# A change to a kernel

A Trainium2 kernel in Tile. Each change is traced through the code before it is run; then its result is given, and at the end why.

## The inputs

From the reference program:

~~~python
D_MODEL = 1024
BATCH = 1
SEQ = 2048
DEPTH = 1
D_MIX = 2 * D_MODEL
D_ATT = D_MIX // 2
ATT_HEAD_DIM = 64
ATT_HEADS = D_ATT // ATT_HEAD_DIM
ATT_STEPS = 128
DILATIONS = (1, 4, 16)
D_SSM = D_MIX - D_ATT
SSM_HEAD_DIM = 64
SSM_HEADS = D_SSM // SSM_HEAD_DIM
SSM_GROUPS = 2
SSM_STATE = 128
CONV_WIDTH = 4
CHUNK = 128
D_CONV = D_SSM + 2 * SSM_GROUPS * SSM_STATE
D_IN_PROJ = 4 * D_ATT + D_SSM + D_CONV + SSM_HEADS
SPLITS = (D_ATT, 2 * D_ATT, 3 * D_ATT, 4 * D_ATT, 4 * D_ATT + D_SSM, 4 * D_ATT + D_SSM + D_CONV)
NORM_EPS = 1e-5
kernel_name = 'hybrid_dilated_attn_ssd_block'
_drawn_inputs = setup_inputs
def setup_inputs(seed: int = 0) -> dict:
    key = jax.random.key(seed)
    ks = jax.random.split(key, 14)
    beta = (8.0 * DEPTH) ** -0.25
    f32 = jnp.float32
    x = jax.random.normal(ks[0], (BATCH, SEQ, D_MODEL), f32)
    col_scale = np.ones((D_IN_PROJ,), np.float32)
    col_scale[2 * D_ATT:3 * D_ATT] = beta
    col_scale[4 * D_ATT + D_SSM:4 * D_ATT + 2 * D_SSM] = beta
    w_in = jax.random.normal(ks[1], (DEPTH, D_MODEL, D_IN_PROJ), f32) * (D_MODEL ** -0.5) * jnp.asarray(col_scale)
    conv_w = jax.random.normal(ks[2], (DEPTH, CONV_WIDTH, D_CONV), f32) * (CONV_WIDTH ** -0.5)
    conv_b = 0.02 * jax.random.normal(ks[3], (DEPTH, D_CONV), f32)
    dt0 = jnp.exp(jax.random.uniform(ks[4], (DEPTH, SSM_HEADS), f32, math.log(1e-3), math.log(1e-1)))
    dt_bias = dt0 + jnp.log(-jnp.expm1(-dt0))
    a_log = jnp.log(jax.random.uniform(ks[5], (DEPTH, SSM_HEADS), f32, 1.0, 16.0))
    d_skip = 1.0 + 0.1 * jax.random.normal(ks[6], (DEPTH, SSM_HEADS), f32)
    att_norm_g = 1.0 + 0.1 * jax.random.normal(ks[7], (DEPTH, D_ATT), f32)
    ssm_norm_g = 1.0 + 0.1 * jax.random.normal(ks[8], (DEPTH, D_SSM), f32)
    w_out = jax.random.normal(ks[9], (DEPTH, D_MIX, D_MODEL), f32) * (D_MIX ** -0.5) * beta
    ln_g = 1.0 + 0.1 * jax.random.normal(ks[10], (DEPTH, D_MODEL), f32)
    ln_b = 0.02 * jax.random.normal(ks[11], (DEPTH, D_MODEL), f32)
    return {'x': x, 'w_in': w_in, 'conv_w': conv_w, 'conv_b': conv_b, 'dt_bias': dt_bias,
            'a_log': a_log, 'd_skip': d_skip, 'att_norm_g': att_norm_g, 'ssm_norm_g': ssm_norm_g,
            'w_out': w_out, 'ln_g': ln_g, 'ln_b': ln_b}
def setup_inputs(seed=0):
    import zlib
    import numpy as np
    out = dict(_drawn_inputs(seed))
    spreads = {}
    factors = {'conv_b': 3.806, 'ln_b': 2.849, 'd_skip': 2.683}
    for name, (base, spread) in spreads.items():
        noise = np.random.default_rng([zlib.crc32(name.encode()), seed]).standard_normal(out[name].shape)
        drawn = base * np.exp(spread * noise) if base else spread * noise
        out[name] = __import__('jax').numpy.asarray(drawn.astype(out[name].dtype))
    for name, factor in factors.items():
        out[name] = (out[name] * factor).astype(out[name].dtype)
    return out
~~~

## The kernel

This version passes the check below. Parts that the changes do not touch are left out, as marked.

~~~python
from contextlib import ExitStack
import numpy as np
import concourse.bass as bass
import concourse.tile as tile
from concourse import mybir
from concourse._compat import with_exitstack
F32 = mybir.dt.float32
F32R = mybir.dt.float32r
AF = mybir.ActivationFunctionType
OP = mybir.AluOpType
PSUM = bass.MemoryType.PSUM
DRAM = bass.MemoryType.DRAM
S = 2048
D = 1024
NR = 16
NJ = 128
# ... lines 17 to 22 left out
def hybrid_layer(ctx, tc, xb, xc, w52, wv, wdt, convw, convb, dtb, alog, dskp, gcol, wout,
# ... lines 24 to 53 left out
    nc.gpsimd.memset(epst, EPS)
    gc = consts.tile([128, 16], F32, name="gc")
    LEFT = ("B11", "T1", "B21", "T2", "B22", "T4", "T3")
    with ExitStack() as c1:
        pp = c1.enter_context(tc.tile_pool(name="pp", bufs=5, space=PSUM))
        ss = c1.enter_context(tc.tile_pool(name="ss", bufs=3, space=PSUM))
        tp = c1.enter_context(tc.tile_pool(name="tp", bufs=1, reuse_waits="tile"))
        T = {}
        def home(nm, x, dt=F32R):
            return tp.tile([128, 4, 512], dt, name=f"T{nm}{x}")
        wp = c1.enter_context(tc.tile_pool(name="wp", bufs=1, reuse_waits="tile"))
        ev = c1.enter_context(tc.tile_pool(name="ev", bufs=6, reuse_waits="tile"))
        late = c1.enter_context(tc.tile_pool(name="late", bufs=1))
        sd, H = None, None
        later, count = {}, [0]
        def after(n, f):
            later.setdefault(count[0] + n, []).append(f)
        def flush():
            while later.get(count[0]):
                later[count[0]].pop(0)()
            count[0] += 1
# ... lines 75 to 96 stand in the diff
                    if "X" in (o, a, b):
                        x, y, z = [v if n == "X" else v[:, 0] for n, v in ((o, x), (a, y), (b, z))]
                    nc.vector.tensor_tensor(x, y, z, op=OP.subtract)
            def split(self, nm, src, ks):
                if ks[0] == 0:
                    T[nm] = [home(nm, x) for x in "hl"]
                for s in self.cut(ks, (src,)):
                    h, l, r = T[nm][0][:, s], T[nm][1][:, s], self.at(src, s)
                    if src == "X":
                        h, l = h[:, 0], l[:, 0]
                    nc.scalar.copy(h, r)
                    nc.vector.tensor_tensor(l, r, h.bitcast(F32), op=OP.subtract)
# ... lines 109 to 119 stand in the diff
                if place:
                    getattr(self, f)(*a, ks, place)
                else:
                    getattr(self, f)(*a, ks)
        def column_load(q, ct0, ct1, queue, part=False):
            def load(nm, ct, h):
                q[nm] = wp.tile([128, 4, 128], F32, name="wr", bufs=7)
                queue.dma_start(q[nm], w52[ct][:, 4 * h:4 * h + 4, :])
            def first():
                if not part:
                    q["S1"] = wp.tile([128, 4, 128], F32, name="wr", bufs=7)
# ... lines 131 to 147 stand in the diff
            def __getitem__(self, i):
                if i not in self.t:
                    if self.wide:
                        self.t[i] = wp.tile([128, 2, 4, 256], F32R, name="w", bufs=3)
                    elif i == 4:
                        self.t[i] = wp.tile([128, 2, 4, 128], F32R, name="w4")
                    else:
                        j, x = (i // 2, i % 2) if i < 4 else (2, i - 5)
                        if j not in self.two:
                            self.two[j] = wp.tile([128, 2, 2, 4, 128], F32R, name="w", bufs=3)
                        self.t[i] = self.two[j][:, x]
                return self.t[i]
# ... lines 160 to 173 stand in the diff
            def third():
                tt("A12", "A12", "A11")
                two(3, "A11")
            return two, [lambda: two(0, "A11"), sums, lambda: two(1, "S1"), lambda: two(2, "A12"),
                         lambda: tt("A11", "S1", "A11"), third,
                         lambda: two(4, "A12"), lambda: two(5, "A22"), lambda: two(6, "A21")]
        def column_reload(W, u, q):
            def step(i):
                t = W[i]
                if i in SUMS:
                    nc.gpsimd.dma_start(t.rearrange("p a k c -> p (a k c)"), d_wc[u, i])
                else:
                    nm = {0: "A11", 2: "A12", 5: "A22"}[i]
                    nc.scalar.copy(t[:, 0], q[nm])
                    nc.gpsimd.tensor_tensor(t[:, 1], q[nm], t[:, 0].bitcast(F32), op=OP.subtract)
            return [lambda i=i: step(i) for i in range(7)]
        def wide_reload(W, s):
            def step(i):
                nc.gpsimd.dma_start(W[i].rearrange("p a k c -> p (a k c)"), d_wv[s, i])
            return [lambda i=i: step(i) for i in range(7)]
        def keep(ps):
            e = ev.tile([128, 512], F32, name="ev")
            nc.scalar.copy(e, ps)
            return e
        def products(W, fin, to=None):
            def mm(ps, i, start=True):
                w, (th, tl) = W[i], T[LEFT[i]]
                for k in range(4):
                    nc.tensor.matmul(ps, w[:, 0, k], th[:, k], start=start and k == 0, stop=False,
                                     skip_group_check=not start)
                    nc.tensor.matmul(ps, w[:, 0, k], tl[:, k], start=False, stop=False,
                                     skip_group_check=not start)
                    nc.tensor.matmul(ps, w[:, 1, k], th[:, k], start=False, stop=(k == 3),
                                     skip_group_check=not start)
            def put(ci, q, a, e, op=OP.add):
                if to:
                    v = lambda x: x.rearrange("p (s j) -> p s j", j=NJ)
                    nc.vector.tensor_tensor(to(ci, q), v(a), v(e), op=op)
                else:
                    nc.vector.tensor_tensor(e, a, e, op=op)
                after(1, lambda: fin(ci, q, e))
            pa, pd, pc, pb = [pp.tile([128, 512], F32, name="pp") for _ in range(4)]
            mm(pa, 0)
            p1 = keep(pa)
            flush()
            mm(pc, 1)
            p5 = keep(pc)
            flush()
            mm(pb, 2)
            put(0, 0, pb, p1)
            flush()
            mm(pa, 3, False)
            u2 = keep(pa)
            flush()
            mm(pc, 4, False)
            put(0, 1, pc, u2)
            flush()
            mm(pd, 5)
            p4 = keep(pd)
            flush()
            mm(pa, 6, False)
            put(1, 1, pa, p5)
            put(1, 0, pa, p4, OP.subtract)
            flush()
        def wide_products(W, fin, ramp=False):
            def mm(ps, i, start=True):
                w, (th, tl) = W[i], T[LEFT[i]]
                order = [(r, k) for r in range(4) for k in range(4)]
                if ramp and i < 4:
                    order.sort(key=lambda x: x[1])
                for r, k in order:
                    o, t = ps[r // 2][:, 256 * (r % 2):256 * (r % 2) + 256], slice(r * NJ, r * NJ + NJ)
                    for j in range(3):
# ... lines 247 to 252 stand in the diff
                    after(1, lambda b=b: fin(ci, q, b, e[b]))
# ... lines 254 to 269 stand in the diff
            mm(pc, 4, False)
            put(0, 1, pc, u2)
            flush()
            pd = [ss.tile([128, 512], F32, name="ss") for _ in range(2)]
            mm(pd, 5)
            p4 = both(pd)
            flush()
            mm(pa, 6, False)
            put(1, 1, pa, p5)
            put(1, 0, pa, p4, OP.subtract)
            flush()
        def fin_v(s, p):
            def f(ci, q, b, e):
                for x in range(2):
                    nc.sync.dma_start(dap(d_v[0], 4 * (8 * p + 4 * q + 2 * b + x) * D + 512 * s + 256 * ci,
                                          [[64 * D, 32], [D, 4], [1, 256]]), e[:, 256 * x:256 * x + 256])
            return f
        def steps_of(p, pool):
            raw = pool.tile([128, 8, 16], F32, name="wd")
            nc.sync.dma_start(raw, wdt)
            wd = pool.tile([128, 8, 32], F32R, name="wdr")
            got = []
            def halves():
# ... lines 293 to 309 stand in the diff
                    for r in range(4):
                        nc.tensor.transpose(ps[:, 128 * x + 32 * r:128 * x + 32 * r + 32],
                                            e[0:32, r * NJ:r * NJ + NJ], ident[0:32, 0:32])
                y = pool.tile([128, 3, 4, 32], F32, name="dt4")
                nc.scalar.copy(y, ps[:, 0:384].rearrange("p (x r c) -> p x r c", x=3, r=4))
                add = lambda o, a, b: nc.vector.tensor_tensor(o, a, b, op=OP.add)
                z = y[:, :, :, 0:16]
                add(z, z, y[:, :, :, 16:32])
                add(z[:, 2], z[:, 2], z[:, 0])
                nc.sync.dma_start(d_dt[:, 8 * p:8 * p + 8].rearrange("p (x r) c -> p x r c", x=2), z[:, 1:3])
            return halves, sums, turn
        def split_w(e, hf, raw, t):
            g = gc[:, e:e + 1]
            nc.scalar.activation(t[:, 0], raw, AF.Copy, scale=g)
            nc.vector.scalar_tensor_tensor(t[:, 1], raw, g, t[:, 0].bitcast(F32), op0=OP.mult, op1=OP.subtract)
            after(2, lambda: nc.gpsimd.dma_start(d_wo[e][:, :, hf * 512:hf * 512 + 512], t.bitcast(F32)))
        def wout_load(pool, j):
            e, hf = j // 2, j % 2
            raw = pool.tile([128, 512], F32, name="woraw", bufs=3)
            nc.scalar.dma_start(raw, wout[e * 128:e * 128 + 128, hf * 512:hf * 512 + 512])
            after(3, lambda: split_w(e, hf, raw, pool.tile([128, 2, 512], F32R, name="wot", bufs=4)))
        def fin_z(p, i):
            def f(ci, q, e):
                nc.scalar.activation(e, e, AF.Silu)
                s = 512 * (2 * p + q)
                nc.sync.dma_start(d_za[i + ci][:, s:s + 512], e)
            return f
        def fin_qk(p, i, to):
            def f(ci, q, e):
                s = 512 * (2 * p + q)
                nc.sync.dma_start(to[i + ci][:, s:s + 512], e)
            return f
        def fin_zs(p, i):
            t = cp.tile([128, 16, 2, 8, 8], F32, name="ez", bufs=1)
            def f(ci, q, e):
                nc.scalar.activation(t[:, :, ci, 4 * q:4 * q + 4].rearrange("p n r j -> p r n j"),
                                     e.rearrange("p (r n j) -> p r n j", r=4, j=8), AF.Silu)
                if (ci, q) == (1, 0):
                    nc.sync.dma_start(dap(d_zs[i // 4], 256 * p + i % 4 * 64,
                                          [[512, 128], [128 * 512, 16], [1, 128]]),
                                      t.rearrange("p n c r j -> p n (c r j)"))
            return f
        def fin_u(i):
            def f(ci, q, e):
                nc.sync.dma_start(d_cu[i + ci][:, q], e)
            return f
        def conv_tile(i, U):
# ... lines 357 to 361 left out
            U.append(u)
        def conv_fin(i, U):
            def f(ci, q, e):
                nc.vector.tensor_copy(U[ci][:, 1 + q, 1:NJ], U[ci][:, 17 + q, 0:NJ - 1])
                if (ci, q) in ((1, 0), (0, 1)):
                    for n, g in conv_steps(U[ci], i + ci):
                        after(n + (3 if i == 10 else 5) * ci, g)
            return f
        def conv_steps(U, i):
            acc, out = {}, []
            def first(c):
                acc[c] = ss.tile([128, 512], F32, name="ss")
                nc.scalar.activation(acc[c], U[:, 4 * c:4 * c + 4, :].rearrange("p s j -> p (s j)"), AF.Copy,
                                     scale=cw[:, i, 0:1])
# ... lines 376 to 378 left out
            def last(c):
                if c == 0:
                    out.append(cp.tile([128, 16, NR, 8], F32, name="co", bufs=1))
# ... lines 382 to 395 left out
            for c in range(4):
                a = 3 * c // 2
                steps.append((a, lambda c=c: first(c)))
                for j in range(1, 4):
                    steps.append((1 + (3 * c + j - 1) // 2, lambda c=c, j=j: tap(c, j)))
                steps.append((2 + (3 * c + 2) // 2, lambda c=c: last(c)))
            return steps
        def decays(dp):
# ... lines 404 to 442 left out
            pc = ss.tile([128, 512], F32, name="ss")
            a2 = adt.rearrange("p n h -> p (n h)")
            nc.tensor.matmul(pc[:, 0:256], tri, a2, start=True, stop=True)
            nc.tensor.matmul(pc[:, 256:512], ones, a2, start=True, stop=True)
            nc.vector.tensor_copy(cs, v3(pc[:, 0:256]))
            nc.vector.tensor_tensor(een, v3(pc[:, 256:496]), cs[:, 0:15], op=OP.subtract)
            nc.scalar.activation(een, een, AF.Exp)
            nc.scalar.activation(dec, v3(pc[:, 256:496]), AF.Exp)
            yield
            pt2 = ss.tile([128, 512], F32, name="ss")
# ... lines 453 to 476 left out
        def ssd1(A):
            n, g, xs, bc, csb = [A[k] for k in ("n", "g", "xs", "bc", "csb")]
            px = ss.tile([128, 512], F32, name="ss")
# ... lines 480 to 483 left out
            A["pb"] = pb = ss.tile([128, 512], F32, name="ss")
            nc.tensor.transpose(pb[:, 0:128], bc[:, 0, :], ident)
            nc.tensor.matmul(pb[:, 128:256], bc[:, 0, :], bc[:, 1, :], start=True, stop=True)
            if n < 15:
                A["bs"] = bs = [sd.tile([128, 128], F32R, name=f"bs{p}", bufs=b) for p, b in (("h", 2), ("l", 1))]
                nc.scalar.copy(bs[0], pb[:, 0:128])
# ... lines 490 to 495 left out
        def ssd2(A):
            n, g, csb, mt, pb = [A[k] for k in ("n", "g", "csb", "mt", "pb")]
            nc.scalar.activation(mt, mt, AF.Exp, scale=-1.0)
            nc.vector.tensor_tensor(pb[:, 256:384], pb[:, 128:256], tri, op=OP.mult)
            if n < 15:
                nc.vector.tensor_tensor(A["bs"][1], pb[:, 0:128], A["bs"][0].bitcast(F32), op=OP.subtract)
            nc.vector.tensor_tensor(mt, mt, pb[:, 256:384][:, None, :].to_broadcast([128, 8, 128]), op=OP.mult)
            if n < 15:
                A["xds"] = xds = [sd.tile([128, 512], F32R, name=f"xde{p}") for p in "hl"]
                nc.scalar.copy(xds[0], A["xde"])
                nc.gpsimd.tensor_tensor(xds[1], A["xde"], xds[0].bitcast(F32), op=OP.subtract)
# ... lines 507 to 516 left out
        def ssd4(A):
            n, g, xdt, mt, xd = [A[k] for k in ("n", "g", "xdt", "mt", "xd")]
            if n:
                po = ss.tile([128, 512], F32, name="ss")
# ... lines 521 to 527 left out
            pd = ss.tile([128, 512], F32, name="ss")
# ... lines 529 to 537 left out
        def ssd5(A):
            n, g, xd, zt = [A[k] for k in ("n", "g", "xd", "zt")]
            if n < 15:
                bs, xds = A["bs"], A["xds"]
                pst = ss.tile([128, 512], F32, name="ss")
                for i, (a, b) in enumerate(((0, 0), (0, 1), (1, 0))):
# ... lines 544 to 561 left out
        layout = [Slots(x[0] == "v") for _, x in jobs]
        units = [(n, g) for n in range(16) for g in range(2)]
        spots = [7 * 26 + 2 + 4 * i if i < 13 else 7 * 36 + 4 * (i - 13) for i in range(32)]
        SSD, U2, Un, Q = {}, None, None, {}
        def ssd_plan():
# ... lines 567 to 570 left out
            def load(i):
                SSD[i] = ssd_load(*units[i])
            for i, at in enumerate(spots):
                n0 = at - count[0]
                after(max(n0 - 6, 0 if i else 1), lambda i=i: load(i))
                after(n0 - 3, lambda i=i: ssd_decay(SSD[i]))
                for d, f in ((0, ssd1), (1, ssd2), (2, ssd3), (3, ssd4), (4, ssd5)):
                    after(n0 + d, lambda i=i, f=f: f(SSD[i]))
        def keep_wide(s):
            return lambda i, t: nc.sync.dma_start(d_wv[s, i], t.rearrange("p a k c -> p (a k c)").bitcast(F32))
        def keep_sums(u):
            def f(i, t):
                if u is not None and i in SUMS:
                    nc.sync.dma_start(d_wc[u, i], t.rearrange("p a k c -> p (a k c)").bitcast(F32))
            return f
        def ask(m, n, queue):
            if m + n >= len(jobs):
                return
# ... lines 589 to 600 stand in the diff
        def prepare(m):
            ph, (kind, i) = jobs[m + 1]
            wide_now = jobs[m][1][0] == "v"
            W, q = layout[m + 1], Q.setdefault(m + 1, {})
            if kind == "v":
                if ph == 1 and i == 1:
# ... lines 607 to 620 stand in the diff
        cps, sub = ExitStack(), ExitStack()
        cp = cps.enter_context(tc.tile_pool(name="cpa", bufs=1, side="right", reuse_waits="tile"))
        with tc.manual_schedule(engines={E.PE, E.DVE, E.Activation, E.Pool}):
# ... lines 624 to 641 stand in the diff
            nc.sync.dma_start(tri, cst[:, 128:256])
            cw = late.tile([128, 12, 4], F32, name="cw")
            nc.sync.dma_start(cw, convw)
            cb = late.tile([128, 12], F32, name="cb")
            nc.sync.dma_start(cb, convb)
            dsk = late.tile([128, 8], F32, name="dsk")
            nc.sync.dma_start(dsk, dskp)
            dts = late.tile([128, 16, 16], F32, name="dts")
# ... lines 650 to 662 stand in the diff
            for t, f in zip((3, 5, 6), dt):
                after(t, f)
            for j in range(16):
                later.setdefault(95 + 4 * j, []).append(lambda j=j: copy_v(0, j))
                later.setdefault(254 + 5 * j, []).append(lambda j=j: copy_v(1, j))
            for j in range(32):
                later.setdefault(8 + 27 * j // 16, []).append(lambda j=j: wout_load(wo, j))
            for m, (ph, (kind, i)) in enumerate(jobs):
                p = ph % 2
                if m + 1 < len(jobs):
# ... lines 673 to 681 stand in the diff
                if kind == "v":
                    if m == 11:
                        dt = steps_of(1, vr)
                        for t, f in zip((1, 5, 6), dt):
                            after(t, f)
                        dps = decays(vr)
                    if m == 12:
                        for t in (1, 2, 3, 3, 4, 4, 5, 5, 6):
                            after(t, lambda: next(dps, None))
                    wide_products(layout[m], fin_v(i, p), m == 0)
                else:
                    if 13 < m + 1 < len(jobs) and jobs[m + 1][1][0] == "c":
                        Un = [None]
                        after(6, lambda i=jobs[m + 1][1][1], U=Un: (U.clear(), conv_tile(i, U)))
                    to = None
                    if kind == "c" and p == 0:
                        fin = fin_u(i)
                    elif kind == "c":
                        U, U2 = U2 or [], None
                        if not U:
                            after(0, lambda i=i, U=U: conv_tile(i, U))
                        after(5, lambda i=i, U=U: conv_tile(i + 1, U))
                        to = lambda ci, q, U=U: U[ci][:, 5 + q:19:4, :]
                        fin = conv_fin(i, U)
                    elif kind == "s":
                        fin = fin_zs(p, i)
                    elif kind == "z":
# ... lines 709 to 711 left out
                    if m == 25:
                        after(5, ssd_plan)
# ... lines 714 to 718 left out
                if m == 10:
                    sub.close()
                    cps.close()
                    vr = sub.enter_context(tc.tile_pool(name="vr2", bufs=1, side="right", reuse_waits="tile"))
                if m == 12:
                    sub.close()
                    cp = cps.enter_context(tc.tile_pool(name="cpb", bufs=1, side="right", reuse_waits="tile"))
            while any(later.values()):
                flush()
    with ExitStack() as c2:
        qk = [c2.enter_context(tc.tile_pool(name=f"qk{i}", bufs=1, side="right", reuse_waits="tile")) for i in range(2)]
        stp = c2.enter_context(tc.tile_pool(name="stp", bufs=2, side="right", reuse_waits="tile"))
        cm_ = c2.enter_context(tc.tile_pool(name="cm", bufs=1, side="right", reuse_waits="tile"))
        psN = c2.enter_context(tc.tile_pool(name="psN", bufs=1, space=PSUM, reuse_waits="tile"))
        io = c2.enter_context(tc.tile_pool(name="io", bufs=1, reuse_waits="tile"))
        psS = c2.enter_context(tc.tile_pool(name="psS", bufs=4, space=PSUM, reuse_waits="tile"))
        psT = c2.enter_context(tc.tile_pool(name="psT", bufs=2, space=PSUM, reuse_waits="tile"))
# ... lines 736 to 745 left out
        def load_tab(A, d, queue=nc.sync):
# ... lines 747 to 749 left out
            queue.dma_start(tb, tabs[2 * pr:2 * pr + 2, :, c0:c0 + tb.shape[2]].rearrange("h p c -> p h c"))
# ... lines 751 to 759 left out
        def stat(A, k, d, h, blk):
            kh = 2 * k + h
            if d == 0:
                c = kh * 16 + blk
            elif d == 1:
                c = 64 + blk // 4 * 16 + kh * 4 + blk % 4
            else:
                c = 128 + kh * 16 + blk
            return A["st"][:, c:c + 1]
        def first(d, qd, b):
            return d == 0 or qd == 0 and (d == 1 or b == 0)
        def permute(A, d):
            src, t = A["q"][0], io.tile([128, 16, 128], F32, name="ex", bufs=3)
            A["q"][d] = t
            for i in range(4):
                if d == 1:
                    for a in range(2):
                        nc.gpsimd.tensor_copy(
                            t.rearrange("p (n b) (a s j) -> p b a n s j", b=4, a=2, s=4)[:, i, a],
                            src.rearrange("p (b s) (n a j) -> p b a n s j", b=4, n=4, a=2)[:, i, a])
                else:
                    nc.gpsimd.tensor_copy(
                        t.rearrange("p n (a r j) -> p n a r j", a=2, j=4)[:, 4 * i:4 * i + 4],
                        src.rearrange("p r (n a j) -> p n a r j", a=2, j=4)[:, 4 * i:4 * i + 4])
        def cols(d, qd, half, i):
            w = 128 if first(d, qd, 2 * i + half) else 192
            return slice(384 - w, 384) if i else slice(0, w)
        def keys(A, d, qd, bq, h, a):
            k, f = A["k"][64 * h:64 * h + 64], first(d, qd, bq)
# ... lines 789 to 821 left out
        def warm(A):
            ps = psT.tile([128, 512], F32, name="T")
            x = A["k"]
            for n in range(2):
                nc.tensor.matmul(ps, x[:, 0, :], x[:, 4:8, :].rearrange("p r j -> p (r j)"), start=True, stop=True)
        def transposes(d, qd, half, P):
            tp = psT.tile([128, 2, 2, 128], F32, name="T")
# ... lines 829 to 833 left out
            new = [i for i in range(2) if not first(d, qd, 2 * i + half)]
            if not new:
                return pt, None
            tc_ = psT.tile([128, 2, 2, 128], F32, name="T")
            for h in range(2):
                nc.tensor.transpose(tc_[:, 0, h], P[:, h, 128:256], ident)
            pc = io.tile([128, 2, 128], F32, name="PC", bufs=2)
            rows = slice(64 * new[0], 128)
            nc.vector.tensor_copy(pc[rows], tc_[rows, 0])
            return pt, pc
        def values(A, d, qd, half, pts):
            pt, pc = pts
            if half == 0:
                if qd == 0:
                    A["num"].append(cm_.tile([128, NR, NJ], F32, name="num", bufs=6))
                A["N"] = [psN.tile([128, 512], F32, name=f"N{i}") for i in range(2)]
            num, v, vs = A["num"][d], A["v"][d], A["vs"].get(d)
            at = lambda bq: 4 * bq + qd if d == 1 else 4 * qd + bq
            out = lambda i, h, lo, hi: A["N"][i][64 * h:64 * h + 64, 128 * half + lo:128 * half + hi]
            def mm(o, l, r, start):
                nc.tensor.matmul(o, l, r, start=start, stop=True, skip_group_check=True)
            for i in range(2):
                m = at(2 * i + half)
                if first(d, qd, 2 * i + half):
                    for h in range(2):
                        mm(out(i, h, 0, 128), v[:, m, 64 * h:64 * h + 64], pt[:, h, i], half == 0)
                    continue
                for a in range(2):
                    for h in range(2):
                        w = (v, vs)[a != i][:, m - (a == i == 0 or a != i), 64 * h:64 * h + 64]
                        mm(out(i, h, 64 * a, 64 * a + 64), w, pt[:, h, i, 64 * a:64 * a + 64], half == 0 and a == 0)
            for a in range(2):
                for i in range(2):
                    m, rows = at(2 * i + half), slice(64 * i, 64 * i + 64)
                    if first(d, qd, 2 * i + half):
                        continue
                    for h in range(2):
                        w = v[rows, m - i] if a == i else vs[rows, m - 2 * i]
                        mm(out(i, h, 64 * a, 64 * a + 64), w[:, 64 * h:64 * h + 64],
                           pc[rows, h, 64 * a:64 * a + 64], False)
            if half == 1:
                for i in range(2):
                    nm = A["N"][i][:, 0:256]
                    if d == 0:
                        nc.scalar.copy(f2(num[:, 4 * qd + 2 * i:4 * qd + 2 * i + 2, :]), nm)
                    elif d == 1:
                        o = num.rearrange("p (b s) (n a j) -> p n b a s j", b=4, a=2, j=16)[:, qd, 2 * i:2 * i + 2]
                        nc.scalar.copy(o, nm.rearrange("p (b a s j) -> p b a s j", b=2, a=2, s=4))
                    else:
                        j = 8 * (4 * qd + 2 * i)
                        nc.scalar.copy(num[:, :, j:j + 16].rearrange("p r (n j) -> p n r j", j=4),
                                       nm.rearrange("p (n r j) -> p n r j", r=16, j=4))
        def statistics(A, part):
            pr, st, dst = A["pr"], A["st"], d_st[A["pr"]]
            w = (128, 64)[part]
            ps = psT.tile([128, 512], F32, name="T")
            nc.tensor.transpose(ps[0:w, 0:128], st[:, 128 * part:128 * part + w], ident)
            t = cm_.tile([128, 128], F32, name="sT", bufs=1)
            rows, j = ((slice(64, 128), 16), (slice(0, 64), 4))[part]
            if part == 0:
                nc.scalar.copy(t[0:64], ps[0:64, 0:128])
            nc.scalar.copy(t[rows].rearrange("p (r a j) -> p a r j", a=2, j=j),
                           ps[rows, 0:128].rearrange("p (a r j) -> p a r j", a=2, j=j))
# ... lines 897 to 901 left out
            else:
                for kh in range(4):
                    nc.sync.dma_start(dap(dst, (8 + kh) * S, [[8, 16], [128, 16], [1, 8]]),
                                      t[16 * kh:16 * kh + 16].rearrange("b (r j) -> b r j", j=8))
# ... lines 906 to 908 left out
        def weights(A, part):
            m_, s_ = A["cm"][:, :, 0], A["cm"][:, :, 1]
            if part == 0:
                mm = A["mm"] = cm_.tile([128, 32], F32, name="mm")
                nc.vector.tensor_tensor(mm, m_[:, 0], m_[:, 1], op=OP.min)
# ... lines 914 to 917 left out
            mm = A["mm"]
# ... lines 919 to 924 left out
        def combine(A, k):
# ... lines 926 to 942 left out
            elif last:
                for i in range(4):
                    u7.append(io.tile([128, 2, 2, 128], F32, name="PT", bufs=4).rearrange("p a b t -> p (a b) t"))
# ... lines 946 to 956 left out
        W, SP, u7, free, os_ = {}, {}, [], [], []
        def big(name, dt=F32R):
            pool, n = ring[name]
            return f2(pool.tile([128, NR, NJ], dt, name=name.split("_")[0], bufs=n))
# ... lines 961 to 969 left out
        def fetch_raw(n, br, u=None):
            u = raw[n, br] = (row() if u is None else u).rearrange("p (c t) -> p c t", t=128)
            queue = nc.gpsimd if (n, br) in ((3, 1), (0, 0), (1, 0)) else nc.sync
# ... lines 973 to 977 left out
        def split(n, br, cs=slice(0, 8), parts=(0, 1)):
# ... lines 979 to 1002 left out
        def product(n, br, hf):
# ... lines 1004 to 1008 left out
            ps = pool.tile([128, 512], F32, name=name)
# ... lines 1010 to 1051 left out
        STEPS = {(0, 0, 0): (None, "v", 0, 2), (0, 0, 1): (None, "vs", 0, 2), (1, 0, 0): (0, "q", 1),
# ... lines 1053 to 1061 left out
        with tc.manual_schedule(engines={E.PE, E.DVE, E.Activation, E.Pool}):
            for i in range(len(todo) + TA + 1):
# ... lines 1064 to 1085 left out
                if i > TA:
# ... lines 1087 to 1093 left out
                    at = d, qd, half
# ... lines 1095 to 1121 left out
                    if at == (2, 0, 0):
                        zt7 = cm_.tile([128, NR, NJ], F32, name="num", bufs=6)
                        nc.gpsimd.dma_start(f2(zt7), d_za[7])
                        X = big("ex", F32)
# ... lines 1126 to 1148 left out
            for i, (k, hf) in enumerate(items):
                n, br = ops[k]
                ps = product(n, br, hf)
# ... lines 1152 to 1250 left out
def kernel(**inputs):
# ... lines 1252 to 1255 left out
    args = [nc.dram_tensor(n, a.shape, mybir.dt.from_np(a.dtype), kind="ExternalInput").ap()
            for n, a in arrays.items()]
    args.append(nc.dram_tensor("out_0_dram", (S, D), F32, kind="ExternalOutput").ap())
# ... lines 1259 to 1261 left out
    got = r.results[0]["out_0_dram"]
    return np.ascontiguousarray(got.reshape(16, 16, 8, 1024)[:, RR].transpose(0, 2, 1, 3).reshape(1, S, 1024))
~~~

## The check

Each version is built for the chip and then run in the instruction-level simulator with its race detector on. The run must end, and the outputs must be finite and agree with the reference within bounds. A version can fail by a data race, a semaphore race, a deadlock, NaN or inf, wrong values, a read of memory that it has not written, or a refusal by the build. The simulator fills memory that was never written with NaN and refuses most reads of bytes that still belong to an earlier tile. Tile gives a tile its slot at its first write; tiles of one tag take their slots in the order in which the code first writes them, while other ready work may be reordered; a deadlock over slots is found when the kernel is built. The race detector takes semaphore waits and drains, with what follows from them, as order. Queue order serves between TensorE's matmuls and transposes, except in the row-tile case below; on another engine it does not order a compute instruction's write after an earlier compute instruction's read, whatever the distance. It also counts as data races, when nothing orders them, two engines on one PSUM bank and 32-partition quadrant, reads included; two matmuls from different row tiles of one tiling mode into one bank and quadrant; and two Pool instructions in which different Q7 cores both read or both write the same 16 partitions, the cores being counted from each operand's start partition. A wait on an engine's compute instruction covers its earlier compute instructions. Most reads of SBUF or PSUM bytes last written under another tensor's name are refused, padding included.

## Change 1, to the kernel above

~~~diff
--- before.py
+++ after.py
@@ -75,22 +75,23 @@
         class Tokens:
             def __init__(self, p):
                 self.p, self.r = p, {}
-            def load(self, n, queue, cuts=1):
-                src = xb[self.p, (0, 1, 3, 2)[n]]
-                if n == 0:
-                    self.r["X"] = x = [wp.tile([128, 512], F32, name="wr", bufs=7) for _ in range(4)]
-                    for k in range(4):
-                        queue.dma_start(x[k], src[:, 512 * k:512 * k + 512])
-                    return
-                nm, at, y = (("R12", "B21", "l"), ("R22", "T4", "l"), ("R21", "T4", "h"))[n - 1]
-                t = self.r[nm] = home(at, y, F32)
-                w = 4 // cuts
-                for c in range(cuts):
-                    queue.dma_start(t[:, w * c:w * c + w].rearrange("p k t -> p (k t)"), src[:, 512 * w * c:512 * w * (c + 1)])
+            BLOCK = {"R11": 0, "R12": 1, "R21": 2, "R22": 3}
+            PLACE = {"R11": ("T1", "l"), "R22": ("T2", "h"), "R21": ("T4", "h")}
+            def load(self, nm, queue, ks=(0, 1, 2, 3), n=4):
+                src = xb[self.p, self.BLOCK[nm]]
+                if nm == "R12":
+                    n = 1
+                    if ks[0] == 0:
+                        self.r["X"] = [wp.tile([128, 512], F32, name="wr", bufs=7) for _ in range(4)]
+                elif ks[0] == 0:
+                    self.r[nm] = home(*self.PLACE[nm], F32)
+                for k in ks[::n]:
+                    t = self.r["X"][k] if nm == "R12" else self.r[nm][:, k:k + n].rearrange("p k t -> p (k t)")
+                    queue.dma_start(t, src[:, 512 * k:512 * (k + n)])
             def at(self, nm, s):
                 return self.r["X"][s.start] if nm == "X" else self.r[nm][:, s]
             def minus(self, o, a, b, ks, place=None):
-                if place and o not in self.r:
+                if place and ks[0] == 0:
                     self.r[o] = home(*place, F32)
                 for s in self.cut(ks, (o, a, b)):
                     x, y, z = [self.at(n, s) if n == "X" else self.at(n, s) for n in (o, a, b)]
@@ -109,11 +110,12 @@
             @staticmethod
             def cut(ks, names):
                 n = 1 if "X" in names else 2
-                return [slice(k, k + n) for k in ks[::n]]
-            STEPS = (("split", "B11", "X"), ("minus", "X", "R12", "X"), ("split", "T1", "X"),
-                     ("minus", "T2", "R22", "X", ("B22", "l")), ("minus", "X", "R22", "R12"), ("split", "B21", "R21"),
-                     ("minus", "T4", "T2", "R21", ("T3", "l")), ("split", "T2", "T2"), ("split", "B22", "R22"),
-                     ("split", "T4", "T4"), ("split", "T3", "X"))
+                return [slice(k, k + min(n, len(ks))) for k in ks[::n]]
+            STEPS = {"B11": ("split", "B11", "R11"), "T1r": ("minus", "T1", "X", "R11", ("B22", "l")),
+                     "T1": ("split", "T1", "T1"), "T2r": ("minus", "T2", "R22", "T1", ("T4", "l")),
+                     "T3r": ("minus", "X", "R22", "X"), "B21": ("split", "B21", "R21"), "B22": ("split", "B22", "R22"),
+                     "T2": ("split", "T2", "T2"), "T4r": ("minus", "T4", "T2", "R21", ("T3", "l")),
+                     "T4": ("split", "T4", "T4"), "T3": ("split", "T3", "X")}
             def step(self, n, ks=(0, 1, 2, 3)):
                 f, *a = self.STEPS[n]
                 place = a.pop() if isinstance(a[-1], tuple) else None
@@ -131,17 +133,15 @@
                 load("A11", ct0, 0)
             steps = [first, lambda: load("A12", ct0, 1), lambda: load("A22", ct1, 1)]
             return steps if part else steps + [lambda: load("A21", ct1, 0)]
-        def wide_load(q, s, queue, pool, cuts=1):
-            def load(nm, ci, kh):
-                q[nm] = pool.tile([128, 4, 256], F32, name=nm) if nm != "A12" else wp.tile([128, 4, 256], F32, name="w4")
-                n = 4 // cuts
-                for c in range(cuts):
-                    queue.dma_start(q[nm][:, n * c:n * c + n].rearrange("p k c -> p (k c)"),
-                                    wv[s, ci, kh][:, 256 * n * c:256 * n * (c + 1)])
-            def first():
-                q["S1"] = pool.tile([128, 4, 256], F32, name="S1")
-                load("A11", 0, 0)
-            return [first, lambda: load("A21", 1, 0), lambda: load("A22", 1, 1), lambda: load("A12", 0, 1)]
+        def wide_load(q, s, pool):
+            def load(nm, queue, ks=(0, 1, 2, 3)):
+                ci, kh = int(nm[1]) - 1, int(nm[2]) - 1
+                if ks[0] == 0:
+                    q[nm] = pool.tile([128, 4, 256], F32, name=nm) if nm != "A12" else wp.tile([128, 4, 256], F32, name="w4")
+                a, b = ks[0], ks[-1] + 1
+                queue.dma_start(q[nm][:, a:b].rearrange("p k c -> p (k c)"), wv[s, ci, kh][:, 256 * a:256 * b])
+            q["S1"] = pool.tile([128, 4, 256], F32, name="S1")
+            return load
         class Slots:
             def __init__(self, wide):
                 self.wide, self.t, self.two = wide, {}, {}
@@ -160,14 +160,13 @@
         SUMS = (1, 3, 4, 6)
         def column_side(W, q, save):
             tt = lambda o, a, b, op=OP.subtract: nc.vector.tensor_tensor(q[o], q[a], q[b], op=op)
-            def two(i, nm, cuts=1):
-                n = 4 // cuts
-                for c in range(cuts):
-                    s = slice(n * c, n * c + n)
-                    h, l, r = W[i][:, 0, s], W[i][:, 1, s], q[nm][:, s]
-                    nc.scalar.copy(h, r)
-                    nc.gpsimd.tensor_tensor(l, r, h.bitcast(F32), op=OP.subtract)
-                save(i, W[i])
+            def two(i, nm, ks=(0, 1, 2, 3)):
+                s = slice(ks[0], ks[-1] + 1)
+                h, l, r = W[i][:, 0, s], W[i][:, 1, s], q[nm][:, s]
+                nc.scalar.copy(h, r)
+                nc.gpsimd.tensor_tensor(l, r, h.bitcast(F32), op=OP.subtract)
+                if ks[-1] == 3:
+                    save(i, W[i])
             def sums():
                 tt("S1", "A21", "A22", OP.add)
                 tt("A21", "A11", "A21")
@@ -247,6 +246,7 @@
                         nc.tensor.matmul(o, (th, tl)[j == 1][:, k, t], w[:, int(j == 2), k],
                                          start=start and r % 2 == k == j == 0, stop=(k == 3 and j == 2),
                                          skip_group_check=True)
+                return ps
             def put(ci, q, a, e, op=OP.add):
                 for b in range(2):
                     nc.vector.tensor_tensor(e[b], a[b], e[b], op=op)
@@ -254,16 +254,17 @@
             both = lambda ps: [keep(x) for x in ps]
             t = [pp.tile([128, 512], F32, name="pp") for _ in range(4)]
             pa, pc = t[0::2], t[1::2]
-            mm(pa, 0)
-            p1 = both(pa)
+            def first():
+                p5.extend(both(mm(pc, 1)))
+                flush()
+            def second():
+                put(0, 0, mm([ss.tile([128, 512], F32, name="ss") for _ in range(2)], 2), p1)
+                flush()
+            p5 = []
+            p1 = both(mm(pa, 0))
             flush()
-            mm(pc, 1)
-            p5 = both(pc)
-            flush()
-            pb = [ss.tile([128, 512], F32, name="ss") for _ in range(2)]
-            mm(pb, 2)
-            put(0, 0, pb, p1)
-            flush()
+            for f in (second, first) if ramp else (first, second):
+                f()
             mm(pa, 3, False)
             u2 = both(pa)
             flush()
@@ -293,17 +294,16 @@
                 nc.scalar.copy(wd[:, :, 0:16], raw)
                 nc.vector.tensor_tensor(wd[:, :, 16:32], raw, wd[:, :, 0:16].bitcast(F32), op=OP.subtract)
             def sums():
-                for pair in (("B11", "B21"), ("T1", "B22")):
-                    ps = ss.tile([128, 512], F32, name="ss")
-                    for a, nm in enumerate(pair):
-                        for k in range(4):
-                            for j, w in ((0, 32), (1, 16)):
-                                nc.tensor.matmul(ps[0:w, :], wd[:, k + 4 * a, 0:w], T[nm][j][:, k],
-                                                 start=(a == k == j == 0), stop=(k == 3 and j == 1), skip_group_check=True)
-                        if a or nm == "B11":
-                            e = ev.tile([128, 512], F32, name="ev")
-                            nc.scalar.copy(e[0:32], ps[0:32])
-                            got.append(e)
+                ps = [ss.tile([128, 512], F32, name="ss") for _ in range(2)]
+                e = [ev.tile([128, 512], F32, name="ev") for _ in range(3)]
+                for c, a, nm, x in ((0, 0, "B11", 0), (1, 0, "T1", None), (1, 1, "B22", 2), (0, 1, "B21", 1)):
+                    for k in range(4):
+                        for j, w in ((0, 32), (1, 16)):
+                            nc.tensor.matmul(ps[c][0:w, :], wd[:, k + 4 * a, 0:w], T[nm][j][:, k],
+                                             start=(a == k == j == 0), stop=(k == 3 and j == 1), skip_group_check=True)
+                    if x is not None:
+                        nc.scalar.copy(e[x][0:32], ps[c][0:32])
+                got.extend(e)
             def turn():
                 ps = ss.tile([128, 512], F32, name="ss")
                 for x, e in enumerate(got):
@@ -589,12 +589,13 @@
             ph, (kind, i) = jobs[m + n]
             if kind == "v":
                 if n == 1 and ph == 1 and i == 1:
-                    for t, f in zip((0, 0, 1, 1), wide_load(Q.setdefault(m + 1, {}), i, queue, vr)):
-                        after(t, f)
+                    f = wide_load(Q.setdefault(m + 1, {}), i, vr)
+                    for t, nm in ((0, "A11"), (0, "A21"), (1, "A22"), (1, "A12")):
+                        after(t, lambda nm=nm: f(nm, queue))
                 return
             if n == 1 and m:
                 return
-            times = ((0, 0, 5, 5), (6, 7, 8, 8))[n - 1] if m == 0 else (5, 6, 7) if m == 35 else (3, 4, 6, 7)
+            times = ((0, 0, 4, 4), (6, 7, 8, 8))[n - 1] if m == 0 else (5, 6, 7) if m == 35 else (3, 4, 6, 7)
             ct = base[kind] + i
             for t, f in zip(times, column_load(Q.setdefault(m + n, {}), ct, ct + 1, queue, ph == 2)):
                 after(t, f)
@@ -607,14 +608,14 @@
                     two, fs = column_side(W, q, keep_wide(1))
                     times = (4, 4, 5, 6, 6, 7, 8, 9, 10)
                 else:
-                    fs, times = wide_reload(W, i), (1, 3, 6, 7, 8, 9, 10)
+                    fs, times = wide_reload(W, i), (2, 4, 6, 7, 8, 9, 10)
             elif ph == 2:
                 fs = column_reload(W, rest.index((kind, i)), q)
                 times = (4, 4, 5, 5, 6, 6, 7) if wide_now else (1, 2, 3, 4, 5, 7, 8)
             else:
                 u = rest.index((kind, i)) if ph == 1 and (kind, i) in rest else None
                 two, fs = column_side(W, q, keep_sums(u))
-                times = (4, 6, 6, 6, 6, 7, 7, 8, 9) if wide_now else (1, 2 + (m == 1), 3 + (m == 1), 3, 4, 5, 6, 7, 8)
+                times = (4, 5, 5, 6, 6, 7, 7, 8, 9) if wide_now else (1, 2 + (m == 1), 3 + (m == 1), 3, 4, 5, 6, 7, 8)
             for t, f in zip(times, fs):
                 after(t, f)
         E = mybir.EngineType
@@ -624,18 +625,29 @@
             tok = Tokens(0)
             Q[0] = {}
             vr = sub.enter_context(tc.tile_pool(name="vr", bufs=1, side="right", reuse_waits="tile"))
-            loads = wide_load(Q[0], 0, nc.sync, vr)
-            wide_load(Q[0], 0, nc.sync, vr, 2)[0]()
-            tok.load(0, nc.sync)
-            tok.load(1, nc.sync, 2)
-            loads[1]()
-            loads[2]()
-            tok.load(2, nc.sync, 2)
-            loads[3]()
-            tok.load(3, nc.sync, 2)
+            load = wide_load(Q[0], 0, vr)
             two, wsteps = column_side(layout[0], Q[0], keep_wide(0))
-            two(0, "A11", 2)
-            tok.step(0)
+            load("A11", nc.sync, (0, 1))
+            tok.load("R11", nc.sync, (0,), 1)
+            tok.load("R11", nc.sync, (1,), 1)
+            load("A11", nc.sync, (2, 3))
+            tok.load("R11", nc.sync, (2,), 1)
+            tok.load("R11", nc.sync, (3,), 1)
+            two(0, "A11", (0, 1))
+            load("A12", nc.scalar)
+            tok.step("B11", (0,))
+            tok.load("R21", nc.scalar, (0, 1), 2)
+            tok.step("B11", (1,))
+            tok.load("R21", nc.scalar, (2, 3), 2)
+            two(0, "A11", (2, 3))
+            tok.step("B11", (2,))
+            load("A21", nc.scalar)
+            tok.step("B11", (3,))
+            load("A22", nc.scalar)
+            tok.load("R12", nc.sync)
+            tok.load("R22", nc.sync, n=2)
+            two(2, "A12")
+            tok.step("B21")
             nc.sync.dma_start(ident, cst[:, 0:128])
             nc.sync.dma_start(gc, gcol)
             tri = late.tile([128, 128], F32, name="tri")
@@ -650,13 +662,14 @@
             cs = late.tile([128, 16, 16], F32, name="cs")
             een = late.tile([128, 15, 16], F32, name="een")
             dec = late.tile([128, 15, 16], F32, name="dec")
-            for n in (1, 2):
-                tok.step(n)
-            for n in (1, 2, 4, 3):
+            for n in (1, 4, 2):
                 wsteps[n]()
-            for t, ns in enumerate(((3, 4, 5, 6), (7,), (8,), (9,), (10,))):
+            tok.step("T1r")
+            tok.step("T1")
+            after(0, lambda: tok.step("T2r"))
+            for t, ns in enumerate((("T2",), ("B22", "T3r"), ("T4r", "T4"), ("T3",))):
                 for n in ns:
-                    after(t, lambda n=n: tok.step(n))
+                    after(t + 1, lambda n=n: tok.step(n))
             for t in range(4):
                 after(t, wsteps[5 + t])
             dt = steps_of(0, vr)
@@ -673,9 +686,10 @@
                     prepare(m)
                     if jobs[m + 1][0] != ph:
                         tok = Tokens(jobs[m + 1][0] % 2)
-                        for t, n in zip((0, 3, 5, 5), range(4)):
-                            after(t, lambda n=n, k=tok: k.load(n, nc.gpsimd))
-                        for t, n in ((3, 0), (5, 1), (6, 2), (6, 3), (6, 4), (7, 5), (7, 6), (8, 7), (9, 8), (10, 9), (11, 10)):
+                        for t, nm in ((0, "R12"), (1, "R11"), (3, "R22"), (5, "R21")):
+                            after(t, lambda nm=nm, k=tok: k.load(nm, nc.gpsimd))
+                        for t, n in ((3, "B11"), (4, "T1r"), (5, "T1"), (6, "T2r"), (6, "T3r"), (7, "B21"), (7, "B22"),
+                                     (8, "T2"), (9, "T4r"), (9, "T4"), (10, "T3")):
                             after(t, lambda n=n, k=tok: k.step(n))
                 ask(m, 1, nc.scalar)
                 ask(m, 2, nc.scalar)
~~~

### Trace

1. The diff in order.
 - `Tokens.load`: R12 becomes the four `wr` tiles under "X". R11, R22 and R21 go to `PLACE`: homes T1/l, T2/h and T4/h, tags `TT1l`, `TT2h` and `TT4h` of pool `tp` (bufs=1).
 - `minus`: a new home when `ks[0] == 0`, in place of a test on `self.r`.
 - `cut` and `STEPS`: single-k slices, named steps, T1 raw in B22/l, T2 raw in T4/l, T4 raw in T3/l.
 - `wide_load` and `two`: partial k ranges; the slots are `wr`, `w4`, `vr` and `w`.
 - `wide_products`: `mm` returns `ps`; with `ramp`, product 2 comes before product 1.
 - `steps_of.sums`: two `ss` banks and three `ev` tiles, in the order B11, T1, B22, B21.
 - `ask` and `prepare`: times.
 - Opening sequence: interleaved loads on sync and scalar, new order of steps.
 - Phase change: new times for loads and steps.

2. Is the algebra unchanged? `BLOCK` gives R11=0, R12=1, R21=2, R22=3. The old indices `(0, 1, 3, 2)[n]` gave R12=1, R22=3, R21=2 and X=0, which agree. The old T1 was R12−X with X=R11; the new `("minus", "T1", "X", "R11", ...)` is R12−R11. T2 is R22−T1, T3 is R22−R12 in X, and T4 is T2−R21, all as before. No sign changes.

3. Partial ranges. `step("B11", (0,))` gives `cut` n = min(2,1) = 1, slice(0,1). `split` makes the homes only for `ks[0] == 0`, so k = 1, 2, 3 write the same two tiles. `R11` is a [128,4,512] tile filled one k at a time before its reader. `two(0, "A11", (0, 1))` and then `(2, 3)` cover 0..3, and `save` fires once, at `ks[-1] == 3`. `load("A11", ..., (2, 3))` does not make a new tile. `R21` with n=2: ks (0,1) takes k=0 and writes 0:2; ks (2,3) writes 2:4. Every byte is written before it is read.

4. `minus` with `ks[0] == 0`: all its callers use the default ks, so one home is made per step. For T3r, o is "X" and place is None, so no home is made; `self.r["X"]` exists from R12. This closes.

5. Weight slots in the opening. Wide W tiles share tag `w` with three buffers. First writes are 0 (`two(0)`), 2 (`two(2, "A12")`), 1 (`wsteps[2]`), then 3 (`wsteps[5]`, flush 0), 4 (flush 1), 5 (flush 2). With ramp, the products run 0, 2, 1, 3: W3 needs W0 free (after mm 0, before flush 0), W4 needs W2 (mm 2, before flush 1), W5 needs W1 (mm 1, before flush 2). This is consistent. `wsteps[4]` overwrites A11 after `wsteps[1]` and after both A11 splits, and S1 is still unsplit but only read. Correct.

6. Product order under ramp. After mm 0, flush 0 runs; `second` uses T["B21"], made by `tok.step("B21")` in the opening; flush 1; `first` uses T["T1"], also made in the opening; flush 2; then mm 3 uses T["T2"]. `p5` is filled before its use in `put(1, 1, pa, p5)`. The `pa` accumulation is unchanged.

7. Homes in the opening, in the order of the code.
 - T1/l holds R11. Its readers are B11 and T1r, both before `tok.step("T1")`, which takes T1/l again. Fine.
 - B22/l holds raw T1. Its readers are T1 and T2r (flush 0). The step B22 is in flush 2, so this is fine.
 - T2/h holds R22, made by `tok.load("R22", nc.sync, n=2)`. Its readers, by `STEPS`, are T2r (`"R22", "T1"`), T3r (`"X", "R22", "X"`) and B22 (`("split", "B22", "R22")`).
 - The step "T2" is `("split", "T2", "T2")`, which makes `home("T2", "h")`, the same tag `TT2h` with one buffer.
 Does T2 come after all three readers of R22?

8. The times. `after(0, lambda: tok.step("T2r"))`, then `enumerate((("T2",), ("B22", "T3r"), ("T4r", "T4"), ("T3",)))` with `after(t + 1, ...)`. Count is 0 there, so T2r runs in flush 0, T2 in flush 1, B22 and T3r in flush 2. T2 therefore precedes two readers of R22.

9. What that means for the slot. In flush 1 `nc.scalar.copy(h, r)` is the first write of the new T2/h tile, and it needs the slot of R22. R22 is given up only when all its accessors are done, among them the `nc.scalar.copy` of B22 and the `nc.vector.tensor_tensor` of B22 and T3r. All of these are traced in flush 2. The block is under `tc.manual_schedule(engines={E.PE, E.DVE, E.Activation, E.Pool})`, so the Activation order is as written: the T2 copy stands ahead of the B22 copy. The T2 copy waits for R22 to be released, and the release waits for a copy behind it on the same in-order engine; the Trainium skill describes the ScalarE queue as strict FIFO. The cycle closes on every schedule.

10. Could another buffer break the cycle? `tp` has bufs=1, `home` passes no other count, and the name `f"T{nm}{x}"` is "TT2h" for both. The dtype (F32 against F32R) does not change the tag. `reuse_waits="tile"` does not change this: the later tile still needs the earlier one's accessors finished. Could B22 have read R22 already? No; its only call at this phase is the one in flush 2. The old code held R22 in T4/l and ran T4 only after T3's subtraction and B22, so it had no such cycle.

11. Phase change, for comparison: R22 is loaded at 3 (after mm 3 has read T2). T2r and T3r are at 6, B22 at 7, T2 at 8, so every reader of R22 comes before T2. R11 is loaded at 1, after mm 1; T1r at 4 takes B22/l after mm 4; T2r at 6 takes T4/l after mm 5; T4r at 9 takes T3/l after mm 6. Here the order is right, which marks the opening as the only place with the swap.

12. `sums` at flush 5: the two `ss` tiles are each accumulated in order, chain 0 B11 then B21, chain 1 T1 then B22. `start` clears only the chain's own bank. The `ev` count is three, as before. The order of `got` is B11, B11+B21, T1+B22, as before. It closes.

13. Weighing. Values, partial loads, weight slots and the later phase close. The opening asks for the single `TT2h` buffer for split T2 while R22 in it still has readers that come later in the fixed Activation and DVE order. This does not depend on timing and is met when slots are assigned, so the build is expected to report a deadlock before anything runs.

Verdict before the run: it deadlocks (chance of passing: 4 in 100).

### Result

The version deadlocked.

~~~text
DeadlockException: Deadlock detected!
Tile TT2h_371 (needed by I-373, InstTensorCopy from kernel.py::108) is waiting for a slot of tag 'TT2h' (without tag= or offset=, a tile's tag is its name) of pool 'tp' (bufs=1); all of that tag's slots are held by TT2h_202.
If the tiles on a line above must be live at the same time, raise bufs= for their tag or give some of them another tag.
  line 1273, in kernel: with tile.TileContext(nc, **OPTS) as tc:
~~~

## Trying a fix

Trace steps 8 and 9 found it: TT2h_371, first written by the split's copy I-373 at kernel.py::108, needs the single TT2h buffer held by TT2h_202, raw R22. B22 and T3r must precede T2; flush 2 still meets product 3, so swapping the flushes suffices.

~~~diff
--- before.py
+++ after.py
@@ -668,5 +668,5 @@
             tok.step("T1")
             after(0, lambda: tok.step("T2r"))
-            for t, ns in enumerate((("T2",), ("B22", "T3r"), ("T4r", "T4"), ("T3",))):
+            for t, ns in enumerate((("B22", "T3r"), ("T2",), ("T4r", "T4"), ("T3",))):
                 for n in ns:
                     after(t + 1, lambda n=n: tok.step(n))
~~~

B22 and T3r now read R22 in flush 1, after T2r has finished with raw T1, and T2 takes its slot in flush 2, just ahead of product 3. T4r and T4 still follow T2. No tile or buffer is added. The remaining risk is a second slot deadlock hidden by the first, in the wr or ev tags or at a phase change; the printed lines show none, so passing is likely. Chance of passing: 84 in 100.

The patched version passed the check.

The run confirms that with B22 and T3r in flush 1 and T2 in flush 2 the build finds no deadlock and the values agree in the simulator; the patched version was not run on a chip. The patch cures the fault for the check, with no added buffer. It gives up one flush of lead: T2 is split directly ahead of product 3. The phase change needs no mending, since its order was already right.

## Why change 1 failed

The deciding rule starts from the check's text: a tile gets its slot at its first write, and where its tag has one buffer the bytes of the earlier tile must be free by then. Under `manual_schedule` the order on Activation and DVE is the written one, so a reader that stands on the same engine after that first write, as the B22 copy does on Activation, or behind an instruction that waits for it, can never free the slot. Before the change R22 lay in T4/l, and the T4 step came after every reader of it.

On a chip. The build stops while the instructions are being ordered, so no program exists and nothing reaches a chip.

The trace in hindsight. The forecast made before the first run was right. Steps 8 and 9 decided it and hold, and step 10 rightly excluded a second buffer. The pass of the patched version supports the closures of steps 2 to 6, 11 and 12 in the simulator, since the patch leaves the lines they rest on unchanged, but it tested none of them alone.

To carry over. When a change parks raw data in a one-buffer home and reorders the steps, list every reader of that data and check that none stands, in its engine's fixed order, behind the first write of the next tile of that tag or behind an instruction that waits for that write, separately for the opening and for the later phase.
